# Hybrid block of attention, gated convolution, output projection and per-layer embedding gate

A Trainium2 kernel in Tile, and a series of changes to it. Each change is traced through the code, then its result is given.

The kernel normalises `x`, projects it into gated depthwise convolution chunks and attention heads, joins both through gated outputs and adds a gated per-layer embedding. Each float32 operand of the projections is split into a high and a low part, made by ScalarE and VectorE, and TensorE sums three products per block in PSUM. `mixed_product` walks units of two K blocks; units marked `*` or `+` use seven products with four helper banks beside the four accumulators, which together are the eight banks that the page "PSUM — Partial Sum Buffer" of the Trainium skill gives. Convolution taps and the layer norm wait in `later` and are emitted by `fill` between units. Tracked dependencies and slot releases order the engines, `pin` keeps chosen instructions in program order, and `queued_behind` holds filled work behind the weight splits.

## The inputs

The reference program's inputs, by name, type and shape:

~~~text
x: float32 [1, 256, 4096]
p: float32 [1, 1, 256, 256]
norm_in_g: float32 [1, 4096]
w_in: float32 [1, 4096, 14336]
rel_table: float32 [1, 16, 513]
w_dw: float32 [1, 31, 2048]
b_dw: float32 [1, 2048]
conv_ln_g: float32 [1, 2048]
conv_ln_b: float32 [1, 2048]
w_pw: float32 [1, 2048, 2048]
b_pw: float32 [1, 2048]
attn_out_g: float32 [1, 2048]
conv_out_g: float32 [1, 2048]
w_out: float32 [1, 4096, 4096]
ple_norm_g: float32 [1, 4096]
w_ple_gate: float32 [1, 4096, 4096]
b_ple_gate: float32 [1, 4096]
w_ple: float32 [1, 256, 4096]
final_g: float32 [4096]
~~~

## The kernel

This version passes the check below. Parts that the changes do not touch are left out, as marked.

~~~python
from collections import deque
from contextlib import ExitStack, contextmanager
from functools import partial
import concourse.bass as bass
import concourse.tile as tile
from concourse import mybir
from concourse.masks import make_identity
from concourse._compat import with_exitstack
F32 = mybir.dt.float32
F32R = mybir.dt.float32r
AF = mybir.ActivationFunctionType
ALU = mybir.AluOpType
AX = mybir.AxisListType
P = 128
NB = 512
KC = 2
WARM = (5, 3, 2)
EPS = 1e-6
NEG = -1e30
@with_exitstack
def hybrid_block(
    ctx: ExitStack,
# ... lines 23 to 43 left out
):
    nc = tc.nc
    _, T, D = x.shape
    NH = T // P
    AW = attn_out_g.shape[1]
    CW = conv_out_g.shape[1]
    H = rel_table.shape[1]
    HD = AW // H
    TAPS = w_dw.shape[1]
    PAD = TAPS - 1
    PLE = p.shape[3]
    KD = D // P
    KCW = CW // P
    GH = NB // HD
    MAXR = (rel_table.shape[2] - 1) // 2
    assert HD == P and NH == 2
    sides = [tc.nc.default_side, bass.opposite_side(tc.nc.default_side)]
    def pool(name, bufs, stack=ctx, side=0, **kw):
        return stack.enter_context(tc.tile_pool(name=name, bufs=bufs, side=sides[side], **kw))
# ... lines 63 to 73 left out
    def tmp_psum():
        return ps_tmp.tile([P, 512], F32, tag="tmp", name="tmp_ps")
    pin = tc.keep_in_program_order
    gin_rows = spool.tile([KD, P], F32, tag="s", name="gin_rows")
# ... lines 78 to 81 left out
    x_first = act.tile([P, NH, NB], F32, tag="act", name="xin")
    def two_columns(w, kb, col, apart):
        rows = w[kb * P : (kb + 1) * P, :]
        return bass.AP(
            tensor=rows.tensor, offset=rows.offset + col,
            ap=[list(rows.ap[0]), [apart, 2], [1, NB]],
        )
    w_first = [wpool.tile([P, 2, NB], F32, tag="w", name="wt") for _ in range(2)]
# ... lines 90 to 96 left out
    idle = spool.tile([P, NB], mybir.dt.bfloat16, tag="pT", name="idle")
    nc.vector.memset(idle, 0.0)
    idle_out = cpool.tile([P, 1], F32, name="idle_out")
    pin(nc.scalar.activation(idle_out, idle[:, :1], AF.Sigmoid))
    idle_ps = tmp_psum()
    def warm(n):
        for _ in range(n):
            pin(nc.tensor.matmul(idle_ps, idle[:, :P], idle, start=True, stop=True))
    warm(WARM[0])
    ident = cpool.tile([P, P], F32, name="ident")
    make_identity(nc, ident)
    mean_w = spool.tile([P, P], F32, name="mean_w", bufs=1)
    nc.gpsimd.memset(mean_w, 1.0 / CW)
    mhalf = cpool.tile([P, NH], F32, name="mhalf")
    nc.gpsimd.memset(mhalf, -0.5)
    def rsqrt(dst, src, n):
        nc.vector.tensor_scalar(dst, src, 1.0 / n, EPS, ALU.mult, ALU.add)
        nc.gpsimd.tensor_tensor(dst, dst, mhalf[:, : dst.shape[1]], ALU.pow)
    gin_ps = tmp_psum()
    pin(nc.tensor.transpose(gin_ps[:, :KD], gin_rows, ident[:KD, :KD]))
    warm(WARM[1])
    g_in = cpool.tile([P, KD], F32, name="g_in")
    pin(nc.vector.tensor_copy(g_in, gin_ps[:, :KD]))
    def big_tile(pool=None):
        return (pool or big).tile([P, 4, 2, T], F32R, tag="big", name="big_t")
    def split_from_psum(dst, i, src, scale):
        hi, lo = dst[:, i, 0, :], dst[:, i, 1, :]
        return (
            nc.scalar.activation(hi, src, AF.Identity, scale=scale),
            nc.vector.scalar_tensor_tensor(
                lo, src, scale, hi.bitcast(F32), ALU.mult, ALU.subtract
            ),
        )
    last_transpose = []
    def transposed(src, blocks, then=lambda ins: None):
        pt = tmp_psum()
        for i, b in enumerate(blocks):
            for h in range(NH):
                last_transpose[:] = [
                    nc.tensor.transpose(
                        pt[:, i * T + h * P : i * T + (h + 1) * P],
                        src[:, h, b * P : (b + 1) * P],
                        ident,
                    )
                ]
                then(*last_transpose)
        return [pt[:, i * T : (i + 1) * T] for i in range(len(blocks))]
    later = deque()
    def fill(n):
        with queued_behind(recent[1:]):
            for _ in range(min(n, len(later))):
                later.popleft()()
    def weight_parts(w, col, k0, kc, tiles=None):
        wt = wpool.tile([P, KC, NB], F32, tag="w", name="wt")
        nc.sync.dma_start(
            wt[:, :kc, :],
            w[k0 * P : (k0 + kc) * P, col : col + NB].rearrange("(k q) n -> q k n", q=P),
        )
        return parts_of(wt, kc, tiles)[0]
    def part_tiles():
        return [wpool.tile([P, KC, NB], F32R, tag=tag, name=tag, bufs=3) for tag in ("wh", "wl")]
    def parts_of(wt, kc, tiles=None):
        if tiles is None:
            tiles = part_tiles()
        wh, wl = tiles
        made = (
            nc.scalar.copy(wh[:, :kc, :], wt[:, :kc, :]),
            nc.vector.tensor_tensor(
                wl[:, :kc, :], wt[:, :kc, :], wh[:, :kc, :].bitcast(F32), ALU.subtract
            ),
        )
        recent[:] = made
        return (wh, wl), made
    recent = []
    @contextmanager
    def queued_behind(made):
        with ExitStack() as queued:
            for ins in made:
                queued.enter_context(tc.issue_after(ins.ins))
            yield
    def accumulate(acc, h, lhs, kb, wh, wl, k, kblocks, then=lambda ins: None):
        t, i = lhs[kb // 4], kb % 4
        xh = t[:, i, 0, h * P : (h + 1) * P]
# ... lines 180 to 188 left out
    def product(w, col, lhs, kblocks, pool=None, tag="acc", fills=2):
        acc = [
            (pool or ps_acc).tile([P, NB], F32, tag=tag, name=f"acc{h}") for h in range(NH)
        ]
        for k0 in range(0, kblocks, KC):
            kc = min(KC, kblocks - k0)
            wh, wl = weight_parts(w, col, k0, kc)
            for k in range(kc):
                for h in range(NH):
                    accumulate(acc[h], h, lhs, k0 + k, wh, wl, k, kblocks)
            fill(fills)
        return acc
    def sum_rows():
        return [spool.tile([P, NB], F32, tag="row", name="comb", bufs=3) for _ in range(2)]
    def combined_parts(dst, at, s, a, a01, a11, g, then=lambda ins: None):
        a00, a10 = a[:, :P], a[:, P:]
        s3, s5, s2, s4 = (s[:, i * P : (i + 1) * P] for i in range(4))
# ... lines 206 to 210 left out
        def split():
            hi, lo = dst[:, at : at + 2, 0, :], dst[:, at : at + 2, 1, :]
            src = s.rearrange("q (i t) -> q i t", t=T)
            then(nc.scalar.copy(hi, src))
            then(nc.vector.tensor_tensor(lo, src, hi.bitcast(F32), ALU.subtract))
        return split
    def combine(dst, at, pts, g):
        a, s = sum_rows()
        nc.scalar.activation(a[:, :T], pts[0], AF.Identity, scale=g[:, :1])
        combined_parts(dst, at, s, a[:, :T], pts[1][:, :P], pts[1][:, P:], g[:, 1:2])()
    def combine_again(dst, at, t, i, rows, then=lambda ins: None):
        a, s = rows
        then(
            nc.vector.tensor_tensor(
                a.rearrange("q (i t) -> q i t", t=T), t[:, i : i + 2, 0, :].bitcast(F32),
                t[:, i : i + 2, 1, :].bitcast(F32), ALU.add,
            )
        )
        return combined_parts(dst, at, s, a[:, :T], a[:, T : T + P], a[:, T + P :], 1.0, then)
    def comb_tile(combs, n_kept=0):
        if len(combs) < D // NB // 2 - 1 + n_kept:
            combs.append(big_tile(more))
        else:
            combs.append(keep.tile([P, 4, 2, T], F32R, tag="comb", name="comb_t"))
    def operand(src, g, c, tiles, combs, pool=None, combined=True):
        t = big_tile(pool)
        if c % 2 == 0:
            comb_tile(combs)
        for pair in range(2):
            blocks = (2 * pair, 2 * pair + 1)
            pts = transposed(src, blocks)
            for b, pt in zip(blocks, pts):
                split_from_psum(t, b, pt, g[:, b : b + 1])
            if pair == 0 and combined:
                combine(combs[c // 2], 2 * (c % 2), pts, g[:, :2])
        tiles.append(t)
    def pair_parts(src):
        tiles = [upool.tile([P, 2, NB], F32R, tag=tag, name=tag) for tag in ("uh", "ul")]
        return parts_of(src, 2, tiles)[0]
    def units(text):
        return [(int(u.rstrip("*+")), u[-1] if u[-1] in "*+" else "") for u in text.split()]
    dense = units("1 0* 3 2* 5 4* 6* 7 8* 9 10* 11 12* 14* 13 15")
    first = units("0 1 3 5 7 9 11 13 15 2* 8 4* 10 6* 12 14")
    early = units("1 3 5 0+ 7 9 2+ 11 13 4+ 15 8 6+ 10 12 14")
    early_six = units("1 3 5 7 0* 9 2* 11 4* 13 6* 15 8* 10* 12 14")
    early_fills = (5, 6, 1, 5, 6, 1, 5, 6, 1, 5, 6, 1, 2, 5, 5, 4)
    six_fills = (4, 6, 7, 1, 5, 1, 5, 1, 5, 1, 2, 4, 6, 6, 6, 4)
    final = units("1 0* 3 2* 5 4* 6* 7 8* 9 10* 12* 11 13 14 15")
    late = units("1 3 5 7 9 11 13 15 0* 2 4* 6 8* 10* 12 14")
    def mixed_product(
        w, col, lhs, comb, order, on_helpers, ahead=None, fills=(0,), on_begin=None, apart=NB,
        left=(), begin=None,
    ):
        c = [[ps_acc.tile([P, NB], F32, tag="acc", name=f"acc{h}{j}") for j in range(2)] for h in range(NH)]
        helper = {}
        begun, ends = set(), {}
        n_left = len(left) // 2
        for n, (_, seven) in enumerate(order[: len(order) - n_left]):
            for name in ("P1", "P5", "P6", "P7", "P2", "P3", "P4") if seven else ("P2", "P3", "P4", "X"):
                ends[name] = n
        banks = {"P2": c[0][0], "P3": c[0][1], "P4": c[1][0], "X": c[1][1]}
        made, held = [], []
        def add_left(h, js, out=None, cols=slice(None)):
            for m in range(0, len(held), 2):
                for j in js:
                    dst = c[h][j] if out is None else out[:, cols]
                    for i, (kb, (wh, wl)) in enumerate(held[m : m + 2]):
                        xh, xl = block(kb, h)
                        for kind, (a, b) in enumerate(((xh, wh), (xl, wh), (xh, wl))):
                            pin(
                                nc.tensor.matmul(
                                    dst, a, b[:, j, cols],
                                    start=out is not None and m + i + kind == 0,
                                    stop=m + i + 1 == len(held) and kind == 2,
                                )
                            )
        def add(name, x, w2, n, final, kinds=range(3), then=lambda ins: None):
            for kind in kinds:
                a, b = ((x[0], w2[0]), (x[1], w2[0]), (x[0], w2[1]))[kind]
                made.append(
                    nc.tensor.matmul(
                        banks[name], a, b, start=name not in begun,
                        stop=final and ends[name] == n and kind == 2 and not (left and name in "P2 P3 P4"),
                    )
                )
                begun.add(name)
                then(made[-1])
        def block(kb, h):
            t = lhs[kb // 4]
            return [t[:, kb % 4, q, h * P : (h + 1) * P] for q in range(2)]
        def add_plain(n, k, wh, wl, **kw):
            pair = order[n][0]
            for j in range(2):
                for h in range(NH):
                    name = (("P2", "P3"), ("P4", "X"))[h][j]
                    add(name, block(2 * pair + k, h), (wh[:, j], wl[:, j]), n, k == 1, **kw)
        sums = {}
        def sums_ahead(n):
            for m in range(n, min(n + 3, len(order))):
                if order[m][1] != "+" or m in sums:
                    continue
                ua = sums[m] = upool.tile([P, 2, NB], F32, tag="u", name="ua")
                rows = w[2 * order[m][0] * P : (2 * order[m][0] + 1) * P, :]
                step = P * rows.ap[0][0]
                def columns(first, step):
                    return bass.AP(
                        tensor=rows.tensor, offset=rows.offset + first,
                        ap=[list(rows.ap[0]), [step, 2], [1, NB]],
                    )
# ... lines 320 to 327 left out
        for n, (pair, seven) in enumerate(order):
# ... lines 329 to 333 left out
            for k in range(2):
                wt = wpool.tile([P, 2, NB], F32, tag="w", name="wt")
# ... lines 336 to 341 left out
            if n >= len(order) - n_left:
                for k in range(2):
                    tiles = left[2 * (n - len(order) + n_left) + k]
                    held.append((2 * pair + k, parts_of(wts[k], 2, tiles and tiles())[0]))
                fill(fills[n % len(fills)])
                continue
            if not seven:
                for k in range(2):
                    add_plain(n, k, *parts_of(wts[k], 2)[0])
                fill(fills[n % len(fills)])
                continue
            begins = not helper
            if begins:
                for name in ("P1", "P5", "P7", "P6"):
                    helper[name] = ps_tmp.tile([P, NB], F32, tag="tmp", name=f"acc_{name}")
                banks.update(helper)
            w0, w1 = wts
            plus = partial(nc.vector.tensor_tensor, op=ALU.add)
            before = list(recent)
            w0h, w0l = parts_of(w0, 1)[0]
            if seven == "+":
                ua = ub = sums[n]
            else:
                ua = upool.tile([P, 2, NB], F32, tag="u", name="ua")
                plus(ua[:, 0], w0[:, 0], w0[:, 1])
                plus(ua[:, 1], w0[:, 1], w1[:, 1])
            with queued_behind(before if seven == "+" else ()):
                uah, ual = pair_parts(ua)
            (w1h, w1l), latest = parts_of(w1, 2)
            if seven != "+":
                ub = upool.tile([P, 2, NB], F32, tag="u", name="ub")
            plus(ub[:, 0], ua[:, 0], w1[:, 1])
            plus(ub[:, 1], ub[:, 0], w1[:, 0])
            ubh, ubl = pair_parts(ub)
            recent[:] = latest
            first = len(made)
            def s_of(i):
                t, at = comb[pair] if isinstance(comb, dict) else (comb[pair // 4], pair % 4)
                return [t[:, at + i // 2, q, (i % 2) * P : (i % 2 + 1) * P] for q in range(2)]
            k0, k1 = 2 * pair, 2 * pair + 1
            add("P1", block(k0, 0), (w0h[:, 0], w0l[:, 0]), n, True)
            add("P5", s_of(1), (uah[:, 0], ual[:, 0]), n, True)
            add("P7", s_of(0), (uah[:, 1], ual[:, 1]), n, True)
            add("P2", block(k1, 0), (w1h[:, 0], w1l[:, 0]), n, True)
            add("P3", s_of(3), (w1h[:, 1], w1l[:, 1]), n, True)
            add("P6", s_of(2), (ubh[:, 0], ubl[:, 0]), n, True)
            add("P4", block(k1, 1), (ubh[:, 1], ubl[:, 1]), n, True)
            if begins and on_begin:
                on_begin()
            if begins:
                tc.add_manual_dep(
                    made[first].ins, last_transpose[0].ins.name,
                    mybir.DependencyInfo(mybir.DependencyClass.NoSync, mybir.DependencyReason.DATA),
                    reason="transposes before the helpers take their banks",
                )
            if n == last_seven:
                on_helpers(helper)
            fill(fills[n % len(fills)])
        after.close()
        return (c, add_left) if left else c
    tt, stt = nc.vector.tensor_tensor, nc.vector.scalar_tensor_tensor
    QUARTERS = ((0, 0), (1, 0), (0, 1), (1, 1))
    def helper_sums(helper, z):
        nc.scalar.copy(z[1][0], helper["P1"])
        tt(z[1][0], helper["P6"], z[1][0], ALU.add)
        tt(z[0][1], helper["P5"], z[1][0], ALU.add)
        tt(z[1][0], helper["P7"], z[1][0], ALU.add)
        tt(z[1][1], helper["P5"], z[1][0], ALU.add)
    def sum_tiles():
        t = [spool.tile([P, NH, NB], F32, tag="stage", name="z") for _ in range(2)]
        return t, [[t[j][:, h] for j in range(2)] for h in range(NH)]
    def scaled_pair(w, col, apart, order, r, fills, **kw):
        t, z = [], []
        def on_helpers(helper):
            for dst, src in zip((t, z), sum_tiles()):
                dst.extend(src)
            nc.scalar.activation(z[0][0], helper["P1"], AF.Identity, scale=r[:, :1])
            helper_sums(helper, z)
            for h, j in QUARTERS[1:]:
                nc.scalar.activation(z[h][j], z[h][j], AF.Identity, scale=r[:, h : h + 1])
        c = mixed_product(w, col, xT, xS, order, on_helpers, fills=fills, apart=apart, **kw)
        for h, j in QUARTERS:
            stt(
                z[h][j], c[h][j], r[:, h : h + 1], z[h][j],
                ALU.mult, ALU.subtract if j else ALU.add,
            )
        return t
    def square_sum(dst, src, scale=1.0):
        junk = spool.tile([P, NB], mybir.dt.bfloat16, tag="junk", name="junk", bufs=1)
        return nc.scalar.activation(junk[:, : src.shape[1]], src, AF.Square, scale=scale, accum_out=dst)
    def rstd_of(partial, n, name):
        r = cpool.tile([P, partial.shape[1]], F32, name=name)
        nc.vector.tensor_reduce(r, partial, AX.X, ALU.add)
        rsqrt(r, r, n)
        return r
    ssq_x = cpool.tile([P, NH, D // NB], F32, name="ssq_x")
    xT = []
    xS = {}
    for c in range(0, 4, 2):
        if c:
            t = upool.tile([P, 4, 2, T], F32R, tag="big", name="big_t", bufs=1)
        else:
            t = keep.tile([P, 4, 2, T], F32R, tag="comb", name="comb_t")
        xS.update({2 * c: (t, 0), 2 * c + 2: (t, 2)})
    r_x = cpool.tile([P, NH], F32, name="r_x")
    def combinations(c, then=lambda ins: None):
        rest = []
        def begin():
            rows = spool.tile([P, 2, NB], F32, tag="stage", name="comb")
            rest.append(
                combine_again(*xS[2 * c], xT[c], 0, (rows[:, 0], rows[:, 1]), then)
            )
        return begin, lambda: rest.pop()()
    def first_pairs(add):
        xin, weights, made = [x_first], [w_first], {}
        n_x = D // NB
        def load(n):
            weights.append([])
            for k in range(2):
                t = wpool.tile([P, 2, NB], F32, tag="w", name="wt")
                pin(nc.sync.dma_start(t, two_columns(w_in0, 2 * first[n][0] + k, o_a, o_g - o_a)))
                weights[n].append(t)
            if n < n_x:
                t = act.tile([P, NH, NB], F32, tag="act", name="xin")
                src = x[0, :, n * NB : (n + 1) * NB].rearrange("(h q) n -> q h n", q=P)
                pin(nc.sync.dma_start(t, src))
                xin.append(t)
        def parts(n, k):
            made[n, k], both = parts_of(weights[n][k], 2)
            for ins in both:
                pin(ins)
        def high(k, cols=slice(0, 2)):
            pin(nc.vector.tensor_copy(made[0, k][0][:, cols], w_first[k][:, cols]))
        def low(k):
            wh, wl = made[0, k]
            pin(nc.vector.tensor_tensor(wl, w_first[k], wh.bitcast(F32), ALU.subtract))
        def operands(c, *banks):
            pts = [zip(blocks, transposed(xin[c], blocks, then=pin)) for blocks in banks]
            for b, pt in (one for turn in zip(*pts) for one in turn):
                both = split_from_psum(xT[c], b, pt, g_in[:, 4 * c + b : 4 * c + b + 1])
                last[:] = [*(pin(i) for i in both), *last_transpose]
        def products(n, k, *kinds):
            for kind in kinds or (range(3),):
                add(n, k, *made[n, k], kinds=kind, then=pin)
# ... lines 486 to 536 left out
    prm_rows = spool.tile([n_rows, P], F32, tag="s", name="prm_rows")
    DWC = 4
    DWR = TAPS * KCW // DWC
    dw_rows = spool.tile([DWR, DWC, P], F32, tag="hd", name="dw_rows", bufs=5)
# ... lines 541 to 548 left out
    prm = cpool.tile([P, n_rows], F32, name="prm")
    ln_g, ln_b, bdw, ga, gc, gp = (prm[:, a : a + n] for a, (_, n) in zip(at, rows))
    dw = spool.tile([P, KCW, TAPS], F32, name="dw", bufs=1)
# ... lines 552 to 570 left out
    def conv_tap(cv, uT, i, b, k):
        if k == PAD:
            nc.vector.tensor_scalar(
                cv[:, i, :], uT[:, i, :], dw[:, b, k : k + 1], bdw[:, b : b + 1], ALU.mult, ALU.add
            )
        else:
            nc.vector.scalar_tensor_tensor(
                cv[:, i, PAD - k :], uT[:, i, : T + k - PAD], dw[:, b, k : k + 1],
                cv[:, i, PAD - k :], ALU.mult, ALU.add,
            )
    def more_combinations(pair):
        if pair in (7, 9):
            c = (pair + 1) // 2
            xS[2 * c] = act.tile([P, 2, 2, T], F32R, tag="act", name="comb_x"), 0
            later.extendleft(reversed(combinations(c)))
    def glu_conv(c):
        if c == 0:
            sg, gate = scaled_pair(
                w_in0, o_a, o_g - o_a, first, r_x, (1,), begin=first_pairs
            )
        else:
            last = c == CW // NB - 1
            sg, gate = scaled_pair(
                w_in0, o_a + c * NB, o_g - o_a, *((early_six, r_x, six_fills) if last else (early, r_x, early_fills)),
                ahead=more_combinations if last else None,
            )
        for h in range(NH):
            nc.scalar.activation(gate[:, h, :], gate[:, h, :], AF.Sigmoid)
            tt(sg[:, h, :], sg[:, h, :], gate[:, h, :], ALU.mult)
        uT = spool.tile([P, 4, T], F32, tag="hd", name="uT", bufs=5)
        for pair in range(2):
            pt = tmp_psum()
            for i in range(2):
                for h in range(NH):
                    b = 2 * pair + i
                    nc.tensor.transpose(
                        pt[:, i * T + h * P : i * T + (h + 1) * P],
                        sg[:, h, b * P : (b + 1) * P],
                        ident,
                    )
            nc.scalar.copy(
                uT[:, 2 * pair : 2 * pair + 2, :], pt.rearrange("q (i t) -> q i t", t=T)
            )
        cv = act.tile([P, 4, T], F32, tag="act", name="cv")
        for i in range(4):
            for k in reversed(range(TAPS)):
                later.append(partial(conv_tap, cv, uT, i, 4 * c + i, k))
        conv.append(cv)
    uS = []
    def layer_norm_swish():
        add = nc.vector.tensor_tensor
        st = {}
        def hd_tile(name):
            return spool.tile([P, 4, T], F32, tag="hd", name=name, bufs=5)
        def fold(s):
            add(s[:, :2, :], s[:, :2, :], s[:, 2:, :], ALU.add)
            add(s[:, 0, :], s[:, 0, :], s[:, 1, :], ALU.add)
            return s[:, 0, :]
        def stat(key, m, scale=1.0):
            st[key] = cpool.tile([P, T], F32, tag="ln_stat", name=key)
            nc.scalar.activation(st[key], m, AF.Identity, scale=scale)
        def mean(s):
            m = tmp_psum()
            nc.tensor.matmul(m[:, :T], mean_w, fold(s), start=True, stop=True)
            stat("mu", m[:, :T])
        def total(c):
            if c == 0:
                st["s"] = hd_tile("lnsum")
                add(st["s"], conv[0], conv[1], ALU.add)
            elif c > 1:
                add(st["s"], st["s"], conv[c], ALU.add)
        def center(c, i):
            cv = conv[c]
            nc.vector.tensor_tensor(cv[:, i, :], cv[:, i, :], st["mu"], ALU.subtract)
        def square(c):
            s = hd_tile("sq")
            nc.scalar.activation(s, conv[c], AF.Square)
            if c == 0:
                st["q"] = s
            else:
                add(st["q"], st["q"], s, ALU.add)
        def variance(s):
            s = fold(s)
            m = tmp_psum()
            for h in range(NH):
                nc.tensor.matmul(
                    m[:, h : h + 1], s[:, h * P : (h + 1) * P], mean_w[:, :1],
                    start=True, stop=True,
                )
            st["r"] = cpool.tile([P, NH], F32, name="r_ln")
            rsqrt(st["r"], m[:, :NH], 1)
        def spread(s):
            m = tmp_psum()
            for h in range(NH):
                d = s[:, 0, h * P : (h + 1) * P]
                nc.vector.tensor_scalar(d, ident, st["r"][:, h : h + 1], None, ALU.mult)
                nc.tensor.matmul(m[:, h * P : (h + 1) * P], mean_w, d, start=True, stop=True)
            stat("rs", m[:, :T], float(CW))
        def swish(c, i):
            cv, b = conv[c], 4 * c + i
            nc.vector.tensor_tensor(cv[:, i, :], cv[:, i, :], st["rs"], ALU.mult)
            nc.scalar.activation(
                cv[:, i, :], cv[:, i, :], AF.Silu,
                scale=ln_g[:, b : b + 1], bias=ln_b[:, b : b + 1],
            )
        def split(c, i):
            if i == 0:
                assert more is not None
                uS.append(big_tile(more))
            hi, lo = uS[c][:, i, 0, :], uS[c][:, i, 1, :]
            nc.scalar.copy(hi, conv[c][:, i, :])
            nc.vector.tensor_tensor(lo, conv[c][:, i, :], hi.bitcast(F32), ALU.subtract)
        n = len(conv)
        rest = [lambda: None] * 4
        later.extend(partial(total, c) for c in range(n))
        later.append(lambda: mean(st["s"]))
        later.extend(rest)
        for c in range(n):
            later.extend(partial(center, c, i) for i in range(4))
            later.append(partial(square, c))
        later.append(lambda: variance(st["q"]))
        later.extend(rest)
        later.append(lambda: spread(st["s"]))
        later.extend(rest)
        for c in range(n):
            later.extend(partial(swish, c, i) for i in range(4))
        for c in range(n):
            later.extend(partial(split, c, i) for i in range(4))
    y_a = []
    ssq_a = cpool.tile([P, NH, AW // NB], F32, name="ssq_a")
    def to_heads(st, name):
        t = spool.tile([P, GH, T], F32, tag="hd", name=name, bufs=5)
        for pair in range(GH // 2):
            pt = tmp_psum()
            for i in range(2):
                for h in range(NH):
                    b = 2 * pair + i
                    nc.tensor.transpose(
                        pt[:, i * T + h * P : i * T + (h + 1) * P],
                        st[:, h, b * P : (b + 1) * P],
                        ident,
                    )
            nc.scalar.copy(
                t[:, 2 * pair : 2 * pair + 2, :], pt.rearrange("q (i t) -> q i t", t=T)
            )
        return t
    def attention(g, qT, kT, v, bias):
        y = act.tile([P, NH, NB], F32, tag="act", name="y_a")
        for hd in range(GH):
            sp = tmp_psum()
            nc.tensor.matmul(sp[:, :P], qT[:, hd, :P], kT[:, hd, :P], start=True, stop=True)
            nc.tensor.matmul(sp[:, P : P + T], qT[:, hd, P:], kT[:, hd, :], start=True, stop=True)
            s = spool.tile([P, P + T], F32, tag="s", name="s")
            nm = spool.tile([P, NH], F32, tag="nm", name="nm")
            den = spool.tile([P, NH], F32, tag="den", name="den")
            for h, (lo, hi) in enumerate(((0, P), (P, P + T))):
                n = hi - lo
                nc.vector.scalar_tensor_tensor(
                    s[:, lo:hi], sp[:, lo:hi], HD ** -0.5, bias[:, hd, n - 1 :: -1],
                    ALU.mult, ALU.add,
                )
                nc.vector.tensor_reduce(nm[:, h : h + 1], s[:, lo:hi], AX.X, ALU.max, negate=True)
                nc.scalar.activation(
                    s[:, lo:hi], s[:, lo:hi], AF.Exp, bias=nm[:, h : h + 1],
                    accum_out=den[:, h : h + 1],
                )
            nc.vector.reciprocal(den, den)
            pt = tmp_psum()
            for j in range(3):
                nc.tensor.transpose(pt[:, j * P : (j + 1) * P], s[:, j * P : (j + 1) * P], ident)
            pT = spool.tile([P, 3 * P], F32, tag="pT", name="pT")
            nc.scalar.copy(pT, pt[:, : 3 * P])
            o = tmp_psum()
            vc = slice(hd * HD, (hd + 1) * HD)
            nc.tensor.matmul(o[:, :HD], pT[:, :P], v[:, 0, vc], start=True, stop=True)
            nc.tensor.matmul(o[:, HD : 2 * HD], pT[:, P : 2 * P], v[:, 0, vc], start=True, stop=False)
            nc.tensor.matmul(o[:, HD : 2 * HD], pT[:, 2 * P :], v[:, 1, vc], start=False, stop=True)
            for h in range(NH):
                nc.scalar.activation(
                    y[:, h, vc], o[:, h * HD : (h + 1) * HD], AF.Identity, scale=den[:, h : h + 1]
                )
        for h in range(NH):
            square_sum(ssq_a[:, h, g : g + 1], y[:, h, :])
        y_a.append(y)
    def heads(g):
        nonlocal more
        bias = spool.tile([P, GH, T], F32, tag="hd", name="bias", bufs=5)
        span = 2 * MAXR + 1
        nc.sync.dma_start(
            bias,
            bass.AP(
                tensor=rel_table.tensor,
                offset=rel_table.offset + g * GH * span + MAXR + P - (T - 1),
                ap=[[1, P], [span, GH], [1, T]],
            ),
        )
        nc.gpsimd.memset(bias[: P // 2, :, : P // 2], NEG)
        q, k = scaled_pair(w_in0, o_q + g * NB, o_k - o_q, early, r_x, (4,) if g == n_g - 1 else early_fills)
        qT, kT = to_heads(q, "qT"), to_heads(k, "kT")
        if g == n_g - 1:
            first_sums.close()
            more = pool("more", 4)
        accv = product(w_in0, o_v + g * NB, xT, KD)
        v = spool.tile([P, NH, NB], F32, tag="hd", name="v", bufs=5)
        for h in range(NH):
            nc.scalar.activation(v[:, h, :], accv[h], AF.Identity, scale=r_x[:, h : h + 1])
        attention(g, qT, kT, v, bias)
    n_g = H // GH
    assert n_g == CW // NB
    glu_conv(0)
    for g in range(n_g):
        if g + 1 < n_g:
            glu_conv(g + 1)
        else:
            layer_norm_swish()
        heads(g)
    r_a = rstd_of(ssq_a, AW, "r_a")
    def broadcast_row(src, n0, n, **kw):
        kw = kw or dict(tag="row", bufs=3)
        t = spool.tile([P, n], F32, name="row", **kw)
        nc.sync.dma_start(
            t, bass.AP(tensor=src.tensor, offset=src.offset + n0, ap=[[0, P], [1, n]])
        )
        return t
    fill(len(later))
    point = units("1 3 4 5 0* 6 2* 7"), units("0 1 2 3 4 5 6 7")
    uC = {}
    for c in range(2):
        uC[2 * c] = act.tile([P, 2, 2, T], F32R, tag="act", name="comb_u"), 0
        scratch = spool.tile([P, 2, NB], F32, tag="stage", name="comb")
        combine_again(*uC[2 * c], uS[c], 0, (scratch[:, 0], scratch[:, 1]))()
    first_scratch.close()
    spool = upool = pool("lpool", 2, side=1)
    y_c = []
    ssq_c = cpool.tile([P, NH, CW // NB], F32, name="ssq_c")
    for c0, order in zip(range(0, CW // NB, 2), point):
        row = broadcast_row(b_pw, c0 * NB, 2 * NB, tag="stage")
        rows = [row[:, j * NB : (j + 1) * NB] for j in range(2)]
        ys, z = [], []
        def y_tiles():
            ys.extend(act.tile([P, NH, NB], F32, tag="act", name="y_c") for _ in range(2))
        def on_helpers(helper):
            y_tiles()
            z.extend([ys[j][:, h, :] for j in range(2)] for h in range(NH))
            tt(z[0][0], helper["P1"], rows[0], ALU.add)
            helper_sums(helper, z)
            for h, j in QUARTERS[1:]:
                tt(z[h][j], z[h][j], rows[j], ALU.subtract if j else ALU.add)
# ... lines 819 to 821 left out
        for h, j in QUARTERS:
            y = ys[j][:, h, :]
            if z:
                tt(y, acc[h][j], y, ALU.subtract if j else ALU.add)
            else:
                tt(y, acc[h][j], rows[j], ALU.add)
            square_sum(ssq_c[:, h, c0 + j : c0 + j + 1], y)
        y_c.extend(ys)
    nc.scalar.activation(idle_out, ssq_c[:, 0, 1:2], AF.Silu)
    r_c = rstd_of(ssq_c, CW, "r_c")
    xS = [xS[0][0]]
    for c in range(2, D // NB):
        if c % 2 == 0:
            comb_tile(xS, 1)
        combine_again(xS[c // 2], 2 * (c % 2), xT[c], 0, sum_rows())()
    def gated(ys, c0, col, r_y, order, ahead):
        _, z = sum_tiles()
        def on_helpers(helper):
            nc.scalar.copy(z[0][0], helper["P1"])
            helper_sums(helper, z)
        acc = mixed_product(w_in0, col + c0 * NB, xT, xS, order, on_helpers, ahead=ahead, fills=(2,))
        for h, j in QUARTERS:
            zz, y = z[h][j], ys[c0 + j][:, h, :]
            tt(zz, acc[h][j], zz, ALU.subtract if j else ALU.add)
            nc.scalar.activation(zz, zz, AF.Silu, scale=r_x[:, h : h + 1])
            later.append(partial(stt, y, y, r_y[:, h : h + 1], zz, ALU.mult, ALU.mult))
    def before_last(make):
        return lambda pair: make(0) if pair == dense[-1][0] else None
    yT, yS = [], []
    def y_ahead(pair):
        while len(yT) < min(pair // 2 + 2, D // NB):
            c = len(yT)
            if c == D // NB - 2:
                fill(len(later))
            y, g, at = (y_a[c], ga, 4 * c) if c < len(y_a) else (y_c[c - len(y_a)], gc, 4 * (c - len(y_a)))
            operand(
                y, g[:, at : at + 4], c, yT, yS, None if c else more, combined=c < D // NB - 1
            )
        if pair == late[9][0]:
            rest = []
            later.append(
                lambda: rest.append(combine_again(yS[-1], 2, yT[-1], 0, sum_rows()))
            )
            later.append(lambda: rest.pop()())
    for ys, o_z, r_y in ((y_a, o_za, r_a), (y_c, o_zc, r_c)):
        for c0 in range(0, len(ys), 2):
            last = ys is y_c and c0 + 2 == len(ys)
            gated(
                ys, c0, o_z, r_y, dense,
# ... lines 871 to 874 left out
    def embedding():
        pin = spool.tile([P, NH, PLE], F32, tag="row", name="pin", bufs=3)
        nc.sync.dma_start(pin, p[0, 0].rearrange("(h q) n -> q h n", q=P))
        pT.append(big_tile(more))
        for b, pt in enumerate(transposed(pin, range(PLE // P))):
            split_from_psum(pT[0], b, pt, 1.0)
    def h_ahead(pair):
        while len(hT) < min(pair // 2 + 2, D // NB):
            c = len(hT)
            operand(hs[c], gp[:, 4 * c : 4 * c + 4], c, hT, hS)
            if len(hT) == D // NB:
                embedding()
    ssq_h = cpool.tile([P, NH, D // NB], F32, name="ssq_h")
    for c0 in range(0, D // NB, 2):
        for j in range(2):
            hc = act.tile([P, NH, NB], F32, tag="act", name="hc")
# ... lines 891 to 895 left out
        def on_helpers(helper):
            _, z = sum_tiles()
            h00, h01, h10, h11 = (hs[c0 + j][:, h, :] for h in range(NH) for j in range(2))
            tt(h00, helper["P1"], h00, ALU.add)
            helper_sums(helper, z)
            tt(h01, h01, z[0][1], ALU.subtract)
            tt(h10, h10, z[1][0], ALU.add)
            tt(h11, h11, z[1][1], ALU.subtract)
# ... lines 904 to 915 left out
    ssq_f = cpool.tile([P, NH, n_f + 2], F32, name="ssq_f")
    nc.vector.memset(ssq_f[:, :, :1], EPS)
    square_f = partial(square_sum, scale=D ** -0.5)
    def gated_pair(c0, order, ahead):
        _, z = sum_tiles()
        rows, fgs = [], []
        def on_begin():
            rows.extend(broadcast_row(b_ple_gate, (c0 + j) * NB, NB) for j in range(2))
        def on_helpers(helper):
            stt(z[0][0], helper["P1"], r_h[:, :1], rows[0], ALU.mult, ALU.add)
            helper_sums(helper, z)
            for h, j in QUARTERS[1:]:
                zz = z[h][j]
                stt(
                    zz, zz, r_h[:, h : h + 1], rows[j],
                    ALU.mult, ALU.subtract if j else ALU.add,
                )
            fgs.extend(broadcast_row(final_g, (c0 + j) * NB, NB) for j in range(2))
# ... lines 934 to 955 left out
    def kept():
        t = big_tile(more).rearrange("q a b t -> q (a b t)")
        return [
            t[:, i * 2 * NB : (i + 1) * 2 * NB].rearrange("q (j n) -> q j n", n=NB)
            for i in range(2)
        ]
    rows, fgs = [], []
    def on_begin():
        rows.extend(broadcast_row(b_ple_gate, (c0 + j) * NB, NB) for j in range(2))
    def scaled(h, j):
        zz = z[h][j]
        return stt(zz, zz, r_h[:, h : h + 1], rows[j], ALU.mult, ALU.subtract if j else ALU.add)
    def on_helpers(helper):
        stt(z[0][0], helper["P1"], r_h[:, :1], rows[0], ALU.mult, ALU.add)
        helper_sums(helper, z)
        fgs.extend(broadcast_row(final_g, (c0 + j) * NB, NB) for j in range(2))
# ... lines 972 to 977 left out
    for j in range(2):
        wt = wpool.tile([P, 2, NB], F32, tag="w", name="wt")
# ... lines 980 to 983 left out
    def embedded(h, j):
        pacc = ps_tmp.tile([P, NB], F32, tag="tmp", name="pacc")
        for k in range(PLE // P):
            accumulate(pacc, h, pT, k, *w_p[j], k, PLE // P, then=pin)
        return pacc
    def gate(h, j, a, op, cols=slice(0, NB)):
        gt = z[h][j][:, cols]
        pin(stt(gt, a, r_h[:, h : h + 1], gt, ALU.mult, op))
        pin(nc.scalar.activation(gt, gt, AF.Sigmoid))
    def add_gated(h, j, pacc, at, cols=slice(0, NB)):
        gt, hc = z[h][j][:, cols], hs[c0 + j][:, h, cols]
        pin(tt(gt, pacc[:, cols], gt, ALU.mult))
        pin(tt(hc, hc, gt, ALU.add))
        return partial(square_f, ssq_f[:, h, at : at + 1], hc)
    def weigh(h, j):
        pin(tt(z[h][j], hs[c0 + j][:, h, :], fgs[j], ALU.mult))
    end = cpool.tile([P, 2, NH], F32, name="end")
    def sum_of(h, at):
        s = end[:, 0, h : h + 1]
        pin(nc.vector.tensor_reduce(s, ssq_f[:, h, :at], AX.X, ALU.add))
        return s
    def rstd_with(h, s, at):
        r = end[:, 1, h : h + 1]
        pin(tt(r, ssq_f[:, h, at : at + 1], s, ALU.add))
        nc.gpsimd.tensor_tensor(r, r, mhalf[:, :1], ALU.pow)
        return r
    def store(h, r, blocks=range(n_f)):
        for c in blocks:
            t = hs[c][:, h, :] if c < c0 else z[h][c - c0]
            if c % 2:
                pin(nc.scalar.activation(t, t, AF.Identity, scale=r))
            else:
                pin(nc.vector.tensor_scalar(t, t, r, None, ALU.mult))
            nc.sync.dma_start(out[0, h * P : (h + 1) * P, c * NB : (c + 1) * NB], t)
# ... lines 1018 to 1036 left out
    for i, cols in enumerate(halves):
        part = ps_acc.tile([P, NB], F32, tag="acc", name="part")
# ... lines 1039 to 1051 left out
_INS = ['x', 'p', 'norm_in_g', 'w_in', 'rel_table', 'w_dw', 'b_dw', 'conv_ln_g', 'conv_ln_b',
        'w_pw', 'b_pw', 'attn_out_g', 'conv_out_g', 'w_out', 'ple_norm_g', 'w_ple_gate',
        'b_ple_gate', 'w_ple', 'final_g']
_OUTS = [((1, 256, 4096), 'float32')]
def kernel(**inputs):
# ... lines 1057 to 1063 left out
    for name in _INS:
        a = _np.ascontiguousarray(inputs[name])
        arrays[f"in_{name}_dram"] = a
        args.append(nc.dram_tensor(f"in_{name}_dram", a.shape, _mybir.dt.from_np(a.dtype), kind="ExternalInput").ap())
    for i, (shape, dtype) in enumerate(_OUTS):
        dt = _mybir.dt.from_np(_np.dtype(dtype))
        args.append(nc.dram_tensor(f"out_{i}_dram", shape, dt, kind="ExternalOutput").ap())
# ... lines 1071 to 1076 left out
~~~

## The check

Each version is built for the chip and then run in the instruction-level simulator with its race detector on. The run must end, and the outputs must be finite and agree with the reference within bounds. A version can fail by a data race (a PSUM bank conflict among them), a semaphore race, a deadlock, NaN or inf, wrong values, a read of memory that it has not written, or a refusal by the build. The simulator fills memory that was never written with NaN and refuses most reads of bytes that still belong to an earlier tile. Tile gives a tile its slot at its first write; tiles of one tag take their slots in the order in which the code first writes them, while other ready work may be reordered; a deadlock over slots is found when the kernel is built.

## Change 1, to the kernel above

~~~diff
--- before.py
+++ after.py
@@ -407,13 +407,14 @@
         tt(z[0][1], helper["P5"], z[1][0], ALU.add)
         tt(z[1][0], helper["P7"], z[1][0], ALU.add)
         tt(z[1][1], helper["P5"], z[1][0], ALU.add)
-    def sum_tiles():
-        t = [spool.tile([P, NH, NB], F32, tag="stage", name="z") for _ in range(2)]
+    def sum_tiles(**kw):
+        kw = kw or dict(tag="stage")
+        t = [spool.tile([P, NH, NB], F32, name="z", **kw) for _ in range(2)]
         return t, [[t[j][:, h] for j in range(2)] for h in range(NH)]
-    def scaled_pair(w, col, apart, order, r, fills, **kw):
+    def scaled_pair(w, col, apart, order, r, fills, home={}, **kw):
         t, z = [], []
         def on_helpers(helper):
-            for dst, src in zip((t, z), sum_tiles()):
+            for dst, src in zip((t, z), sum_tiles(**home)):
                 dst.extend(src)
             nc.scalar.activation(z[0][0], helper["P1"], AF.Identity, scale=r[:, :1])
             helper_sums(helper, z)
@@ -770,11 +771,21 @@
         if g == n_g - 1:
             first_sums.close()
             more = pool("more", 4)
-        accv = product(w_in0, o_v + g * NB, xT, KD)
-        v = spool.tile([P, NH, NB], F32, tag="hd", name="v", bufs=5)
-        for h in range(NH):
-            nc.scalar.activation(v[:, h, :], accv[h], AF.Identity, scale=r_x[:, h : h + 1])
-        attention(g, qT, kT, v, bias)
+        if g == 0:
+            values.extend(
+                scaled_pair(
+                    w_in0, o_v, NB, early, r_x, early_fills, home=dict(tag="hd", bufs=5)
+                )
+            )
+        elif g > 1:
+            accv = product(w_in0, o_v + g * NB, xT, KD)
+            values.append(spool.tile([P, NH, NB], F32, tag="hd", name="v", bufs=5))
+            for h in range(NH):
+                nc.scalar.activation(
+                    values[g][:, h, :], accv[h], AF.Identity, scale=r_x[:, h : h + 1]
+                )
+        attention(g, qT, kT, values[g], bias)
+    values = []
     n_g = H // GH
     assert n_g == CW // NB
     glu_conv(0)
~~~

The change computes the attention values of groups 0 and 1 together in one `scaled_pair` call, into two `hd` tiles kept in `values`, and leaves the later groups on `product`. Two things are to be checked: whether the five `hd` slots suffice while `uT`, `bias`, `qT`, `kT` and both value tiles are live, and whether `values[1]` stays intact until `attention(1)` reads it.

Tag `hd` has five slots. When `helper_sums` runs for the values, `bias`, `qT`, `kT` and the first value tile hold four; `uT` of chunk 1 holds the fifth until its taps leave `later`. In `heads(3)` the kernel above pops 64 entries before `more` opens, and 55 entries of the norm precede `split`; nine taps must outlast the 96 pops of `heads(2)`, so a chunk has at least 105, since smaller chunks leave nothing over from the ones before. Through the first unit of `glu_conv(2)`, 64 + 64 + 64 + 5 = 197 of at least 210 are popped.

Thus `tt(z[0][1], helper["P5"], z[1][0], ALU.add)` has no slot. `z[1][0]` cannot be finished, so three of four `acc` banks stay held. `glu_conv(2)` opens one; its first unit keeps two `wh` tiles, the second gets the third and lacks a fourth, and its `fill` is queued behind that split. In `attention`, `o` of heads 0 and 1 waits for `v[:, 1, vc]` on the two `tmp` banks beside P5 and P7, so `bias`, `qT` and `kT` stay. The circle is closed.

Nothing overwrites `values[1]`; it is the tile never given a slot.

Verdict: it deadlocks.

Result: the version deadlocked.

~~~text
DeadlockException: Deadlock detected!
Tile z_3047 (needed by I-3051, InstTensorTensor from kernel.py::407) is waiting for a slot of tag 'hd' of pool 'spool' (bufs=5); all of that tag's slots are held by bias_1750, kT_2469, qT_2456, uT_1736, z_3046.
Tile ua_3603 (needed by I-3604, InstDMACopy from kernel.py::320) is waiting for a slot of tag 'u' of pool 'upool' (bufs=2); all of that tag's slots are held by ua_3339, ua_3473.
Tile wh_3358 (needed by I-3360, InstTensorCopy from kernel.py::163) is waiting for a slot of tag 'wh' (without tag= or offset=, a tile's tag is its name) of pool 'wpool' (bufs=3); all of that tag's slots are held by wh_3298, wh_3314, wh_3342.
[cut]
~~~

## Change 2, to the kernel above

~~~diff
--- before.py
+++ after.py
@@ -135,7 +135,7 @@
                 last_transpose[:] = [
                     nc.tensor.transpose(
                         pt[:, i * T + h * P : i * T + (h + 1) * P],
-                        src[:, h, b * P : (b + 1) * P],
+                        src[:, h, b] if len(src.shape) == 4 else src[:, h, b * P : (b + 1) * P],
                         ident,
                     )
                 ]
@@ -407,13 +407,14 @@
         tt(z[0][1], helper["P5"], z[1][0], ALU.add)
         tt(z[1][0], helper["P7"], z[1][0], ALU.add)
         tt(z[1][1], helper["P5"], z[1][0], ALU.add)
-    def sum_tiles():
-        t = [spool.tile([P, NH, NB], F32, tag="stage", name="z") for _ in range(2)]
+    def sum_tiles(**kw):
+        kw = kw or dict(tag="stage")
+        t = [spool.tile([P, NH, NB], F32, name="z", **kw) for _ in range(2)]
         return t, [[t[j][:, h] for j in range(2)] for h in range(NH)]
-    def scaled_pair(w, col, apart, order, r, fills, **kw):
+    def scaled_pair(w, col, apart, order, r, fills, home={}, **kw):
         t, z = [], []
         def on_helpers(helper):
-            for dst, src in zip((t, z), sum_tiles()):
+            for dst, src in zip((t, z), sum_tiles(**home)):
                 dst.extend(src)
             nc.scalar.activation(z[0][0], helper["P1"], AF.Identity, scale=r[:, :1])
             helper_sums(helper, z)
@@ -428,7 +429,8 @@
         return t
     def square_sum(dst, src, scale=1.0):
         junk = spool.tile([P, NB], mybir.dt.bfloat16, tag="junk", name="junk", bufs=1)
-        return nc.scalar.activation(junk[:, : src.shape[1]], src, AF.Square, scale=scale, accum_out=dst)
+        to = junk.rearrange("q (g d) -> q g d", d=src.shape[2]) if len(src.shape) == 3 else junk[:, : src.shape[1]]
+        return nc.scalar.activation(to, src, AF.Square, scale=scale, accum_out=dst)
     def rstd_of(partial, n, name):
         r = cpool.tile([P, partial.shape[1]], F32, name=name)
         nc.vector.tensor_reduce(r, partial, AX.X, ALU.add)
@@ -698,8 +700,7 @@
             later.extend(partial(split, c, i) for i in range(4))
     y_a = []
     ssq_a = cpool.tile([P, NH, AW // NB], F32, name="ssq_a")
-    def to_heads(st, name):
-        t = spool.tile([P, GH, T], F32, tag="hd", name=name, bufs=5)
+    def to_heads(st, t):
         for pair in range(GH // 2):
             pt = tmp_psum()
             for i in range(2):
@@ -714,8 +715,9 @@
                 t[:, 2 * pair : 2 * pair + 2, :], pt.rearrange("q (i t) -> q i t", t=T)
             )
         return t
-    def attention(g, qT, kT, v, bias):
-        y = act.tile([P, NH, NB], F32, tag="act", name="y_a")
+    def attention(g):
+        qT, kT, v, bias = qs[g], ks.pop(g), vs.pop(g), biases.pop(g)
+        y = qT.rearrange("q g (h d) -> q h g d", h=NH)
         for hd in range(GH):
             sp = tmp_psum()
             nc.tensor.matmul(sp[:, :P], qT[:, hd, :P], kT[:, hd, :P], start=True, stop=True)
@@ -747,14 +749,16 @@
             nc.tensor.matmul(o[:, HD : 2 * HD], pT[:, 2 * P :], v[:, 1, vc], start=False, stop=True)
             for h in range(NH):
                 nc.scalar.activation(
-                    y[:, h, vc], o[:, h * HD : (h + 1) * HD], AF.Identity, scale=den[:, h : h + 1]
+                    y[:, h, hd], o[:, h * HD : (h + 1) * HD], AF.Identity, scale=den[:, h : h + 1]
                 )
         for h in range(NH):
-            square_sum(ssq_a[:, h, g : g + 1], y[:, h, :])
+            square_sum(ssq_a[:, h, g : g + 1], y[:, h])
         y_a.append(y)
-    def heads(g):
-        nonlocal more
-        bias = spool.tile([P, GH, T], F32, tag="hd", name="bias", bufs=5)
+    qs, ks, vs, biases = {}, {}, {}, {}
+    def hd_tile(name):
+        return spool.tile([P, GH, T], F32, tag="hd", name=name, bufs=5)
+    def load_bias(g):
+        bias = biases[g] = hd_tile("bias")
         span = 2 * MAXR + 1
         nc.sync.dma_start(
             bias,
@@ -765,25 +769,43 @@
             ),
         )
         nc.gpsimd.memset(bias[: P // 2, :, : P // 2], NEG)
-        q, k = scaled_pair(w_in0, o_q + g * NB, o_k - o_q, early, r_x, (4,) if g == n_g - 1 else early_fills)
-        qT, kT = to_heads(q, "qT"), to_heads(k, "kT")
-        if g == n_g - 1:
-            first_sums.close()
-            more = pool("more", 4)
+    def keys(g, fills):
+        q, k = scaled_pair(w_in0, o_q + g * NB, o_k - o_q, early, r_x, fills)
+        qs[g] = act.tile([P, GH, T], F32, tag="act", name="qT")
+        to_heads(q, qs[g])
+        ks[g] = hd_tile("kT")
+        to_heads(k, ks[g])
+    def paired_values(g, order, fills, **kw):
+        vs[g], vs[g + 1] = scaled_pair(w_in0, o_v + g * NB, NB, order, r_x, fills, **kw)
+    def single_values(g):
         accv = product(w_in0, o_v + g * NB, xT, KD)
-        v = spool.tile([P, NH, NB], F32, tag="hd", name="v", bufs=5)
+        vs[g] = spool.tile([P, NH, NB], F32, tag="hd", name="v", bufs=5)
         for h in range(NH):
-            nc.scalar.activation(v[:, h, :], accv[h], AF.Identity, scale=r_x[:, h : h + 1])
-        attention(g, qT, kT, v, bias)
+            nc.scalar.activation(vs[g][:, h, :], accv[h], AF.Identity, scale=r_x[:, h : h + 1])
     n_g = H // GH
-    assert n_g == CW // NB
+    assert n_g == CW // NB == 4
     glu_conv(0)
-    for g in range(n_g):
-        if g + 1 < n_g:
-            glu_conv(g + 1)
-        else:
-            layer_norm_swish()
-        heads(g)
+    glu_conv(1)
+    load_bias(0)
+    keys(0, early_fills)
+    paired_values(0, early, early_fills, home=dict(tag="hd", bufs=5))
+    attention(0)
+    glu_conv(2)
+    load_bias(1)
+    keys(1, early_fills)
+    attention(1)
+    glu_conv(3)
+    load_bias(2)
+    keys(2, early_fills)
+    single_values(2)
+    attention(2)
+    layer_norm_swish()
+    load_bias(3)
+    keys(3, (4,))
+    first_sums.close()
+    more = pool("more", 4)
+    single_values(3)
+    attention(3)
     r_a = rstd_of(ssq_a, AW, "r_a")
     def broadcast_row(src, n0, n, **kw):
         kw = kw or dict(tag="row", bufs=3)
@@ -841,9 +863,11 @@
             helper_sums(helper, z)
         acc = mixed_product(w_in0, col + c0 * NB, xT, xS, order, on_helpers, ahead=ahead, fills=(2,))
         for h, j in QUARTERS:
-            zz, y = z[h][j], ys[c0 + j][:, h, :]
+            zz, y = z[h][j], ys[c0 + j][:, h]
             tt(zz, acc[h][j], zz, ALU.subtract if j else ALU.add)
             nc.scalar.activation(zz, zz, AF.Silu, scale=r_x[:, h : h + 1])
+            if len(y.shape) == 3:
+                zz = zz.rearrange("q (g d) -> q g d", d=HD)
             later.append(partial(stt, y, y, r_y[:, h : h + 1], zz, ALU.mult, ALU.mult))
     def before_last(make):
         return lambda pair: make(0) if pair == dense[-1][0] else None
~~~

The change reorders the head stages, pairs the first two groups' values, and keeps each `qT` in an `act` tile that `attention` overwrites with its output. Two things are to be checked: whether each block of `qT` is read by its score matmuls before `y` replaces it, and whether the five `hd` slots hold everything live when `vs[0]` and `vs[1]` are first written.

`y` is `qT.rearrange("q g (h d) -> q h g d", h=NH)`, so `y[:, h, hd]` is `qT[:, hd, h * P : (h + 1) * P]`, one half of block `hd`. The two score matmuls of iteration `hd` read both halves of that block and are its only readers as a query. The activation that writes `y[:, h, hd]` reads `o`, which needs `pT`, `pt`, `s` and so `sp`, the output of those matmuls. The write follows both reads by data, and other blocks are untouched.

A chunk has 4·TAPS taps. That equals `DWR`, TAPS·16/4, the partition count of `dw_rows`, so it is at most 128. `glu_conv(1)` and `keys(0)` each pop 64 entries, so every tap on chunk 0's `uT` stands before `paired_values` in the code, and none needs a value tile. At unit 12 `on_helpers` first writes `vs[0]` and `vs[1]`. The live `hd` tiles are then chunk 1's `uT`, `bias`, `kT` and the two values: five for five slots, since `qs[0]` lies in `act`.

Verdict: it passes the check.

Result: the version passed the check.

## Change 3, on top of change 2

~~~diff
--- before.py
+++ after.py
@@ -143,9 +143,8 @@
         return [pt[:, i * T : (i + 1) * T] for i in range(len(blocks))]
     later = deque()
     def fill(n):
-        with queued_behind(recent[1:]):
-            for _ in range(min(n, len(later))):
-                later.popleft()()
+        for _ in range(min(n, len(later))):
+            later.popleft()()
     def weight_parts(w, col, k0, kc, tiles=None):
         wt = wpool.tile([P, KC, NB], F32, tag="w", name="wt")
         nc.sync.dma_start(
@@ -252,9 +251,10 @@
     dense = units("1 0* 3 2* 5 4* 6* 7 8* 9 10* 11 12* 14* 13 15")
     first = units("0 1 3 5 7 9 11 13 15 2* 8 4* 10 6* 12 14")
     early = units("1 3 5 0+ 7 9 2+ 11 13 4+ 15 8 6+ 10 12 14")
-    early_six = units("1 3 5 7 0* 9 2* 11 4* 13 6* 15 8* 10* 12 14")
+    early_six = units("1 3 5 0+ 7 2* 9 4+ 11 6* 13 8+ 15 10* 12 14")
     early_fills = (5, 6, 1, 5, 6, 1, 5, 6, 1, 5, 6, 1, 2, 5, 5, 4)
-    six_fills = (4, 6, 7, 1, 5, 1, 5, 1, 5, 1, 2, 4, 6, 6, 6, 4)
+    six_fills = (6, 6, 1, 5, 1, 5, 1, 5, 1, 5, 1, 5, 1, 6, 7, 7)
+    norm_fills = (5, 5, 2, 5, 5, 2, 5, 5, 2, 5, 5, 2, 2, 4, 5, 5)
     final = units("1 0* 3 2* 5 4* 6* 7 8* 9 10* 12* 11 13 14 15")
     late = units("1 3 5 7 9 11 13 15 0* 2 4* 6 8* 10* 12 14")
     def mixed_product(
@@ -362,18 +362,17 @@
             if seven == "+":
                 ua = ub = sums[n]
             else:
-                ua = upool.tile([P, 2, NB], F32, tag="u", name="ua")
+                ua = ub = upool.tile([P, 2, NB], F32, tag="u", name="ua")
                 plus(ua[:, 0], w0[:, 0], w0[:, 1])
                 plus(ua[:, 1], w0[:, 1], w1[:, 1])
             with queued_behind(before if seven == "+" else ()):
                 uah, ual = pair_parts(ua)
-            (w1h, w1l), latest = parts_of(w1, 2)
-            if seven != "+":
+            w1h, w1l = parts_of(w1, 2)[0]
+            if seven == "*" and not sums:
                 ub = upool.tile([P, 2, NB], F32, tag="u", name="ub")
             plus(ub[:, 0], ua[:, 0], w1[:, 1])
             plus(ub[:, 1], ub[:, 0], w1[:, 0])
             ubh, ubl = pair_parts(ub)
-            recent[:] = latest
             first = len(made)
             def s_of(i):
                 t, at = comb[pair] if isinstance(comb, dict) else (comb[pair // 4], pair % 4)
@@ -622,8 +621,6 @@
     def layer_norm_swish():
         add = nc.vector.tensor_tensor
         st = {}
-        def hd_tile(name):
-            return spool.tile([P, 4, T], F32, tag="hd", name=name, bufs=5)
         def fold(s):
             add(s[:, :2, :], s[:, :2, :], s[:, 2:, :], ALU.add)
             add(s[:, 0, :], s[:, 0, :], s[:, 1, :], ALU.add)
@@ -801,7 +798,7 @@
     attention(2)
     layer_norm_swish()
     load_bias(3)
-    keys(3, (4,))
+    keys(3, norm_fills)
     first_sums.close()
     more = pool("more", 4)
     single_values(3)
~~~

The change mixes `+` and `*` units in `early_six`, lets a `*` unit reuse `ua` as `ub` once `sums` has entries, and drops the queueing in `fill`. Two things are to be checked: whether `pair_parts(ua)` reads `ua` before the in-place sums overwrite it, and whether the `u` slots free up in the order in which `sums_ahead` and the `*` units write them.

In a `*` unit of `early_six`, `ua` and `ub` are now one tile. `pair_parts(ua)` hands it to `parts_of`, whose ScalarE copy and VectorE subtract read both halves. `plus(ub[:, 0], ua[:, 0], w1[:, 1])` and `plus(ub[:, 1], ub[:, 0], w1[:, 0])` follow in the code, so the tracked write-after-read dependency holds them until both reads end. Neither sum needs `ua[:, 1]`, so its loss changes no value.

The tag `u` has at least two slots, because a `*` unit of the version it starts from reads `ua` while it writes a separate `ub`. `early_six` has `+` at units 3, 7 and 11 and `*` at 5, 9 and 13, and `sums_ahead(n)` covers units n to n+2. Unit 5 therefore holds the sum for 7 and its own tile, unit 9 the sum for 11 and its own, unit 13 only its own: never more than two. `sums` is filled before unit 5, so no `*` unit there adds a `ub`. The older tile's last readers are splits of an earlier unit, which wait for no later `u` tile, so its slot is released in order. `queued_behind` in `fill` only added order, so dropping it removes no tracked dependency.

Verdict: it passes the check.

Result: the version passed the check.

## Change 4, on top of change 3

~~~diff
--- before.py
+++ after.py
@@ -251,15 +251,17 @@
     dense = units("1 0* 3 2* 5 4* 6* 7 8* 9 10* 11 12* 14* 13 15")
     first = units("0 1 3 5 7 9 11 13 15 2* 8 4* 10 6* 12 14")
     early = units("1 3 5 0+ 7 9 2+ 11 13 4+ 15 8 6+ 10 12 14")
+    early_five = units("1 3 5 0+ 7 9 2+ 11 4* 13 6+ 15 8* 10 12 14")
     early_six = units("1 3 5 0+ 7 2* 9 4+ 11 6* 13 8+ 15 10* 12 14")
     early_fills = (5, 6, 1, 5, 6, 1, 5, 6, 1, 5, 6, 1, 2, 5, 5, 4)
     six_fills = (6, 6, 1, 5, 1, 5, 1, 5, 1, 5, 1, 5, 1, 6, 7, 7)
-    norm_fills = (5, 5, 2, 5, 5, 2, 5, 5, 2, 5, 5, 2, 2, 4, 5, 5)
+    norm = units("1 3 5 7 9 11 0+ 13 2* 15 4+ 8 6* 10 12 14")
+    norm_fills = (7, 8, 8, 8, 6, 4, 2, 3, 2, 3, 2, 2, 0, 6, 5, 5)
     final = units("1 0* 3 2* 5 4* 6* 7 8* 9 10* 12* 11 13 14 15")
     late = units("1 3 5 7 9 11 13 15 0* 2 4* 6 8* 10* 12 14")
     def mixed_product(
         w, col, lhs, comb, order, on_helpers, ahead=None, fills=(0,), on_begin=None, apart=NB,
-        left=(), begin=None,
+        left=(), begin=None, after_sevens=lambda: None,
     ):
         c = [[ps_acc.tile([P, NB], F32, tag="acc", name=f"acc{h}{j}") for j in range(2)] for h in range(NH)]
         helper = {}
@@ -395,6 +397,7 @@
                 )
             if n == last_seven:
                 on_helpers(helper)
+                after_sevens()
             fill(fills[n % len(fills)])
         after.close()
         return (c, add_left) if left else c
@@ -406,14 +409,14 @@
         tt(z[0][1], helper["P5"], z[1][0], ALU.add)
         tt(z[1][0], helper["P7"], z[1][0], ALU.add)
         tt(z[1][1], helper["P5"], z[1][0], ALU.add)
-    def sum_tiles(**kw):
-        kw = kw or dict(tag="stage")
-        t = [spool.tile([P, NH, NB], F32, name="z", **kw) for _ in range(2)]
+    def sum_tiles(*homes):
+        homes = homes or (dict(tag="stage"),) * 2
+        t = [spool.tile([P, NH, NB], F32, name="z", **kw) for kw in homes]
         return t, [[t[j][:, h] for j in range(2)] for h in range(NH)]
-    def scaled_pair(w, col, apart, order, r, fills, home={}, **kw):
+    def scaled_pair(w, col, apart, order, r, fills, homes=(), **kw):
         t, z = [], []
         def on_helpers(helper):
-            for dst, src in zip((t, z), sum_tiles(**home)):
+            for dst, src in zip((t, z), sum_tiles(*homes)):
                 dst.extend(src)
             nc.scalar.activation(z[0][0], helper["P1"], AF.Identity, scale=r[:, :1])
             helper_sums(helper, z)
@@ -590,10 +593,10 @@
                 w_in0, o_a, o_g - o_a, first, r_x, (1,), begin=first_pairs
             )
         else:
-            last = c == CW // NB - 1
             sg, gate = scaled_pair(
-                w_in0, o_a + c * NB, o_g - o_a, *((early_six, r_x, six_fills) if last else (early, r_x, early_fills)),
-                ahead=more_combinations if last else None,
+                w_in0, o_a + c * NB, o_g - o_a,
+                *((early, r_x, early_fills) if c == 1 else (early_six, r_x, six_fills)),
+                ahead=more_combinations if c == 2 else None,
             )
         for h in range(NH):
             nc.scalar.activation(gate[:, h, :], gate[:, h, :], AF.Sigmoid)
@@ -766,42 +769,48 @@
             ),
         )
         nc.gpsimd.memset(bias[: P // 2, :, : P // 2], NEG)
-    def keys(g, fills):
-        q, k = scaled_pair(w_in0, o_q + g * NB, o_k - o_q, early, r_x, fills)
+    home = dict(tag="hd", bufs=5)
+    def queries_of(g, st):
         qs[g] = act.tile([P, GH, T], F32, tag="act", name="qT")
-        to_heads(q, qs[g])
+        to_heads(st, qs[g])
+    def keys_of(g, st):
         ks[g] = hd_tile("kT")
-        to_heads(k, ks[g])
-    def paired_values(g, order, fills, **kw):
-        vs[g], vs[g + 1] = scaled_pair(w_in0, o_v + g * NB, NB, order, r_x, fills, **kw)
-    def single_values(g):
-        accv = product(w_in0, o_v + g * NB, xT, KD)
-        vs[g] = spool.tile([P, NH, NB], F32, tag="hd", name="v", bufs=5)
-        for h in range(NH):
-            nc.scalar.activation(vs[g][:, h, :], accv[h], AF.Identity, scale=r_x[:, h : h + 1])
+        to_heads(st, ks[g])
+    def heads(*parts, order=None, fills=early_fills, **kw):
+        cols = [o + g * NB for o, g in parts]
+        tiles = scaled_pair(
+            w_in0, cols[0], cols[1] - cols[0], order or early, r_x, fills,
+            homes=[home if o == o_v else dict(tag="stage") for o, _ in parts], **kw
+        )
+        for (o, g), t in zip(parts, tiles):
+            if o == o_v:
+                vs[g] = t
+            else:
+                (queries_of if o == o_q else keys_of)(g, t)
+    def open_late():
+        nonlocal more
+        first_sums.close()
+        more = pool("more", 4)
     n_g = H // GH
     assert n_g == CW // NB == 4
     glu_conv(0)
     glu_conv(1)
     load_bias(0)
-    keys(0, early_fills)
-    paired_values(0, early, early_fills, home=dict(tag="hd", bufs=5))
+    heads((o_q, 0), (o_k, 0))
+    heads((o_v, 0), (o_v, 1))
     attention(0)
     glu_conv(2)
     load_bias(1)
-    keys(1, early_fills)
+    heads((o_q, 1), (o_k, 1))
     attention(1)
     glu_conv(3)
     load_bias(2)
-    keys(2, early_fills)
-    single_values(2)
+    heads((o_q, 2), (o_k, 2))
+    heads((o_q, 3), (o_v, 2), order=early_five)
     attention(2)
     layer_norm_swish()
     load_bias(3)
-    keys(3, norm_fills)
-    first_sums.close()
-    more = pool("more", 4)
-    single_values(3)
+    heads((o_k, 3), (o_v, 3), order=norm, fills=norm_fills, after_sevens=open_late)
     attention(3)
     r_a = rstd_of(ssq_a, AW, "r_a")
     def broadcast_row(src, n0, n, **kw):
~~~

The change forms all queries, keys and values in pairs through `heads`, builds the `comb_x` tiles in `glu_conv(2)`, and opens `more` inside the last product. Two things are to be checked: whether the `act` slots suffice with `comb_x` live until its last seven-product unit, and whether `open_late` runs after the last use of the `first_sums` tiles and before any `split`.

The tag `act` has at least eight slots, for the eight `hc` tiles that live together until `store`. In `glu_conv(3)` seven `act` tiles are live: three `cv`, `qs[0]`, `qs[1]`, `xS[8]` and `xS[10]`. Its `10*` unit is the last reader of `xS[10]`. The fourth `cv` and `qs[2]` then make eight with `xS[8]`. `early_five` reads `xS[8]` last in `8*`, unit 12, and `qs[3]` is written after that product, so it takes the freed slot. `attention` adds none, since `y` is a view of `qT`.

The last seven-product unit of `norm` is `6*`, unit 12, and `after_sevens()` follows its products and `on_helpers(helper)`. Units 13 to 15 are plain; they and the work after them use `wpool`, `spool` and `act`, which the version it starts from also uses after `first_sums.close()`. The fills of units 0 to 11 sum to 55. The norm queues 4 + 1 + 4 + 20 + 1 + 4 + 1 + 4 + 16 = 55 entries ahead of the first `split`, so every `split` finds `more` open.

Verdict: it passes the check.

Result: the version passed the check.

## Change 5, to the kernel above

~~~diff
--- before.py
+++ after.py
@@ -428,7 +428,8 @@
         return t
     def square_sum(dst, src, scale=1.0):
         junk = spool.tile([P, NB], mybir.dt.bfloat16, tag="junk", name="junk", bufs=1)
-        return nc.scalar.activation(junk[:, : src.shape[1]], src, AF.Square, scale=scale, accum_out=dst)
+        to = junk.rearrange("q (g d) -> q g d", d=src.shape[2]) if len(src.shape) == 3 else junk[:, : src.shape[1]]
+        return nc.scalar.activation(to, src, AF.Square, scale=scale, accum_out=dst)
     def rstd_of(partial, n, name):
         r = cpool.tile([P, partial.shape[1]], F32, name=name)
         nc.vector.tensor_reduce(r, partial, AX.X, ALU.add)
@@ -589,10 +590,10 @@
                 w_in0, o_a, o_g - o_a, first, r_x, (1,), begin=first_pairs
             )
         else:
-            last = c == CW // NB - 1
             sg, gate = scaled_pair(
-                w_in0, o_a + c * NB, o_g - o_a, *((early_six, r_x, six_fills) if last else (early, r_x, early_fills)),
-                ahead=more_combinations if last else None,
+                w_in0, o_a + c * NB, o_g - o_a,
+                *((early, r_x, early_fills) if c == 1 else (early_six, r_x, six_fills)),
+                ahead=more_combinations if c == 2 else None,
             )
         for h in range(NH):
             nc.scalar.activation(gate[:, h, :], gate[:, h, :], AF.Sigmoid)
~~~

The change builds the `comb_x` tiles in `glu_conv(2)` instead of `glu_conv(3)`, runs `early_six` in both, and lets `square_sum` take a three-dimensional source. Two things are to be checked: whether `xS[8]` and `xS[10]` are written before the first product that reads them, and whether the `act` slots suffice while both stay live through `glu_conv(3)`.

`more_combinations` acts on pairs 7 and 9, units 3 and 5 of `early_six`. Each call puts two entries at the front of `later`: one that runs `combine_again` and one that splits its result into `xS[8]` or `xS[10]`. The fills of units 6 to 11 alone pop 5 + 1 + 5 + 1 + 2 + 4 = 18 entries, more than those four. The first readers are `8*` and `10*`, units 12 and 13 of `glu_conv(2)`, through `comb[pair]`, so the writes stand before the reads and the tracked dependency orders them. `glu_conv(1)` runs `early`, which has neither unit.

During `glu_conv(3)` the live `act` tiles are `cv` of chunks 0 to 2, `y_a[0]`, `y_a[1]` and two `comb_x` tiles: seven. The tag has at least eight slots, for the eight `hc` tiles live together until `store`. The fourth `cv` is first written by taps queued after that product, whose `8*` and `10*` units are the last readers of `comb_x`; the heads run `early`, whose seven-product units are pairs 0, 2, 4 and 6. Sources of `square_sum` stay two-dimensional, so its output slice is unchanged.

Verdict: it passes the check.

Result: the version passed the check.
